# A change to a kernel

A Trainium2 kernel in Tile. Each change is traced through the code before it is run; then its result is given, and at the end why.

## The inputs

From the reference program:

~~~python
D_MODEL = 1024
BATCH = 1
SEQ = 1024
DEPTH = 1
ATTN_HEADS = 4
HEAD_DIM = 64
V_HEAD_DIM = 2 * HEAD_DIM
ATTN_WIDTH = ATTN_HEADS * V_HEAD_DIM
QK_WIDTH = ATTN_HEADS * 2 * HEAD_DIM
ROT_DIM = HEAD_DIM // 4
ROPE_THETA = 500000.0
Q_BLOCK = 128
LAMBDA_INIT_SCALE = 0.1
SSM_WIDTH = D_MODEL // 2
SSM_GROUP = 16
SSM_GROUPS = SSM_WIDTH // SSM_GROUP
SSM_STATE = 64
DT_MIN = 1e-3
DT_MAX = 1e-1
EPS = 1e-6
IN_SIZES = (QK_WIDTH, QK_WIDTH, ATTN_WIDTH, ATTN_WIDTH, SSM_WIDTH, SSM_WIDTH, D_MODEL, D_MODEL)
IN_WIDTH = sum(IN_SIZES)
IN_OFFSETS = tuple(int(o) for o in np.cumsum(IN_SIZES)[:-1])
kernel_name = "hybrid_diffattn_s5_encoder_block"
~~~

The reference program's inputs, by name, type and shape:

~~~text
x: float32 [1, 1024, 1024]
c: float32 [1, 1024]
positions: int32 [1, 1024]
w_ada: float32 [1, 1024, 3072]
b_ada: float32 [1, 3072]
g_pre: float32 [1, 1024]
w_in: float32 [1, 1024, 5120]
lam_qk: float32 [1, 4, 64]
g_subln: float32 [1, 128]
ssm_lam_re: float32 [1, 2, 32, 64]
ssm_lam_im: float32 [1, 2, 32, 64]
ssm_log_dt: float32 [1, 2, 32]
ssm_b_re: float32 [1, 2, 32, 64, 16]
ssm_b_im: float32 [1, 2, 32, 64, 16]
ssm_c_re: float32 [1, 2, 32, 16, 64]
ssm_c_im: float32 [1, 2, 32, 16, 64]
ssm_d: float32 [1, 512]
w_glu: float32 [1, 512, 512]
b_glu: float32 [1, 512]
w_up_attn: float32 [1, 512, 1024]
w_up_ssm: float32 [1, 512, 1024]
w_out: float32 [1, 1024, 1024]
g_final: float32 [1024]
~~~

## The kernel

This version passes the check below. Parts that the changes do not touch are left out, as marked.

~~~python
import math
from collections import deque
from contextlib import ExitStack
import concourse.bass as bass
import concourse.tile as tile
from concourse import mybir
from concourse._compat import with_exitstack
F32 = mybir.dt.float32
F32R = mybir.dt.float32r
I32 = mybir.dt.int32
AF = mybir.ActivationFunctionType
ALU = mybir.AluOpType
# ... lines 13 to 15 left out
P = 128
D = 1024
S = 1024
KD = D // P
T = 8
# ... lines 21 to 62 left out
):
    nc = tc.nc
    V, A, G, PE, SP = nc.vector, nc.scalar, nc.gpsimd, nc.tensor, nc.sync
# ... lines 66 to 71 left out
    def sub(o, a, b, e=None):
        tt(o, a, b, ALU.subtract, e)
    def ts(o, a, s1, s2, op0, op1=None, e=None):
        if op1 is None:
            (e or V).tensor_scalar(out=o, in0=a, scalar1=s1, scalar2=None, op0=op0)
        else:
            (e or V).tensor_scalar(out=o, in0=a, scalar1=s1, scalar2=s2, op0=op0, op1=op1)
    def stt(o, a, s, b, op0, op1):
        V.scalar_tensor_tensor(out=o, in0=a, scalar=s, in1=b, op0=op0, op1=op1)
    def act(o, i, f, **kw):
        A.activation(out=o, in_=i, func=f, **kw)
    def f32(ap):
        return ap.bitcast(F32)
    def split(hi, lo, src, lo_eng=None):
        act(hi, src, AF.Copy)
        sub(lo, src, f32(hi), lo_eng)
    pp = ctx.enter_context(tc.tile_pool(name="pp", bufs=1, side="left"))
    ps_mm = ctx.enter_context(tc.tile_pool(name="ps_mm", bufs=2, space=PSUM, side="left"))
    dr = ctx.enter_context(tc.tile_pool(name="dr", bufs=1, space=DRAM))
    cst = pp.tile([P, C_W], F32, name="cst")
    ident = cst[:, C_ID:C_ID + P]
    ones = pp.tile([P, 1], F32, name="ones")
    cols = pp.tile([P, 48], F32, name="cols")
    lamc = pp.tile([P, 1], F32, name="lamc")
    silc = pp.tile([P, KD], F32, name="silc")
    CC, CG, CB, CBG, CSUB = 0, 8, 16, 40, 44
    ud = dr.tile([512, S], F32, name="ud")
    yd = dr.tile([512, S], F32, name="yd")
    kd = dr.tile([8, P, 240], F32, name="kd")
    zsd = dr.tile([4, P, S], F32, name="zsd")
    gsd = dr.tile([8, P, S], F32, name="gsd")
    pad = dr.tile([8, P, S], F32, name="pad")
    ofd = dr.tile([4, P, S], F32, name="ofd")
    gad = dr.tile([8, P, S], F32, name="gad")
    zad = dr.tile([4, P, S], F32, name="zad")
    gd = dr.tile([1, D], F32, name="gd")
    w0 = w_in[0]
    OQ, OK, OV, OZA, OU, OZS, OGA, OGS = 0, 512, 1024, 1536, 2048, 2560, 3072, 4096
    GA1 = 3
    YF, YA, YB, YC, YL = 10.5, 2.6, 4.6, 2.8, 3.0
    NPE = (3, 4, 2, 1, 0, 0, 0, 1)
    WN = 16
    plan = []
    for b in range(4):
        plan.append((w0, OU + b * P, 8))
    for b in range(4):
        plan.append((w0, OZS + b * P, 8))
    for b in range(4):
        plan.append((w0, OZA + b * P, 8))
    for m in range(8):
        plan.append((w0, OGS + m * P, 8))
    for m in range(GA1):
        plan.append((w0, OGA + m * P, 8))
    for n in range(2):
        plan.append((w_glu[0], n * 2 * P, 4))
    for m in range(4):
        plan.append((w_up_ssm[0], m * 2 * P, 4))
    for o in (OQ, OK, OV):
        plan.append((w0, o, 8))
    for h in range(1, 4):
        for o in (OQ, OK, OV):
            plan.append((w0, o + h * P, 8))
    for m in range(GA1, 8):
        plan.append((w0, OGA + m * P, 8))
    for m in range(4):
        plan.append((w_up_attn[0], m * 2 * P, 4))
    w_state = {"load": 0, "split": 0, "get": 0, "eng": V}
    w_raw, w_hl = {}, {}
    def w_load(t=None):
        i = w_state["load"]
        if i >= len(plan):
            return
        src, c0, k = plan[i]
        n = 8 * P // k
        if t is None:
            t = pp.tile([P, 8 * P], F32, tag="wr", bufs=2, name="wr")
        SP.dma_start(out=t[:].rearrange("p (k n) -> p k n", k=k), in_=src[:, c0:c0 + n].rearrange("(k p) n -> p k n", p=P))
        w_raw[i] = t
        w_state["load"] += 1
    def w_split():
        i = w_state["split"]
        if i >= len(plan):
            return
# ... lines 155 to 161 stand in the diff
    def w_get(c0=None):
        i = w_state["get"]
        assert c0 is None or plan[i][1] == c0, (i, plan[i][1], c0)
        while w_state["load"] <= i:
            w_load()
        while w_state["split"] <= i:
            w_split()
        w_state["get"] += 1
        return w_hl.pop(i)
    def w_ahead():
        i = w_state["get"]
        while w_state["split"] <= min(i, len(plan) - 1):
            while w_state["load"] <= w_state["split"]:
                w_load()
            w_split()
        while w_state["load"] <= min(i + 1, len(plan) - 1):
            w_load()
    def unit(c0, K, rh, rl, evac, pool=None, w=None, off=0, ahead=True):
        wh, wl = w or w_get(c0)
        for hf in range(2):
            ps = (pool or ps_mm).tile([P, 512], F32, tag="mm", name="mm")
            sl = slice(hf * 512, hf * 512 + 512)
            n = 0
            for k in range(K):
                for a, r in ((wh, rh), (wh, rl), (wl, rh)):
                    PE.matmul(out=ps, lhsT=a[:, k, off:off + P], rhs=r[:, k, sl], start=(n == 0), stop=(n == 3 * K - 1))
                    n += 1
                if ahead and hf == 0 and k == 0:
                    w_ahead()
                yield 0.66
            evac(hf, sl, ps)
    def unit_pair(c0, rh, rl, evacs, pool=None):
        w = w_get(c0)
        for b in range(2):
            yield from unit(c0, 4, rh, rl, evacs[b], pool, w, b * P, b == 0)
    def run_all(g):
        for _ in g:
            pass
    def drive(main, fill):
        budget = 0.0
        for q in main:
            budget += q or 0.1
            while budget > 0:
                w = next(fill, None)
                if w is None:
                    budget = 0.0
                else:
                    budget -= w
    def chain(*gs):
        for g in gs:
            yield from g
    def rr_merge(*gs):
        gs = list(gs)
        while gs:
            for g in list(gs):
                if next(g, gs) is gs:
                    gs.remove(g)
                else:
                    yield 0.1
    def rsqrt_gen(pool, ss, n, scale, tg, res):
        v = pool.tile([P, n], F32, tag=tg + "v", name="rqv")
        i = pool.tile([P, n], I32, tag=tg + "i", name="nri")
        y = pool.tile([P, n], F32, tag=tg + "y", name="nry")
        t = pool.tile([P, n], F32, tag=tg + "t", name="nrt")
        res.append(y)
        ts(v, ss, scale, EPS, ALU.mult, ALU.add)
        yield
        ts(i, v[:].bitcast(I32), 1, None, ALU.logical_shift_right)
        yield
        ts(y[:].bitcast(I32), i, -1.0, float(0x5F3759DF), ALU.mult, ALU.add)
        yield
        for _ in range(3):
            mul(t, y, y)
            yield
            stt(t, t, -0.5, v, ALU.mult, ALU.mult)
            yield
            stt(y, t, 1.5, y, ALU.add, ALU.mult)
            yield
    def exp_precise(pool, dst, src, n, tg="ex"):
        xc = pool.tile([P, n], F32, tag=tg + "0", name="ex0")
# ... lines 242 to 308 left out
    def cmul(o_r, o_i, ar, ai, br, bi, t, e=None):
# ... lines 310 to 312 left out
        sub(o_r, o_r, t, e)
        mul(t, ai, br, e)
        add(o_i, o_i, t, e)
    def limit(g, n):
        for _ in range(n):
            if next(g, g) is g:
# ... lines 319 to 322 left out
    def startup():
# ... lines 324 to 326 left out
        xq = tc.alloc_tile_pool(name="xq", bufs=1, side="right")
# ... lines 328 to 343 left out
        def load_x(t):
            xt.append(xq.tile([P, D], F32, tag="x", bufs=T, name="x"))
            SP.dma_start(out=xt[t], in_=xv[t])
        def load_wa(k):
# ... lines 348 to 350 left out
            for a in range(2):
                SP.dma_start(out=w[:, :, a], in_=wav[:, :, a * D + k * P:a * D + k * P + P])
        SP.dma_start(out=cst, in_=cst_in)
# ... lines 354 to 374 left out
        for q in range(4):
            G.dma_start(out=dd[32 * q:32 * q + 32], in_=dv[q].partition_broadcast(32))
        G.dma_start(out=lq, in_=lam_qk[0].partition_broadcast(P))
# ... lines 378 to 388 left out
        def params_copy():
            pr_["pr"] = pr = sm("pr", 3)
            V.tensor_copy(out=pr, in_=pr_.pop("ps")[:, 0:96].rearrange("p (a g) -> p a g", a=3))
# ... lines 392 to 412 left out
        def csq(o_r, o_i, i_r, i_i, t):
# ... lines 414 to 417 left out
            sub(o_r, o_r, t)
            yield
        def grow(tab, n, m, t):
# ... lines 421 to 428 left out
            sub(o_r, o_r, t[0][:, 0:n])
            add(o_i, o_i, t[1][:, 0:n])
            yield
        def seed(tab, m):
            G.memset(tab[:, 0, 0], 1.0)
            G.memset(tab[:, 1, 0], 0.0)
# ... lines 435 to 438 left out
        def params_b():
            mag, sn, co, lr, li, den = (small[k] for k in ("mag", "sn", "co", "lr", "li", "den"))
            are, aim = sb("are"), sb("aim")
# ... lines 442 to 445 left out
            def coef():
# ... lines 447 to 455 left out
                sub(ci, ci, t1)
# ... lines 457 to 474 left out
            def e_pow():
                cur = (co, sn)
                t0 = sb("et0")
                for q in range(8):
# ... lines 479 to 481 left out
                    if q >= 2:
                        es.append(nxt)
                    if q == 1:
                        half.append(nxt)
# ... lines 486 to 507 left out
            def f_gen():
# ... lines 509 to 515 left out
                sub(fi, fi, t1)
# ... lines 517 to 521 left out
            mul(dd, dd, bc(cst[:, C_EYE:C_EYE + 16], 1, [P, 8, 16]), G)
            yield
        def put_tabs():
# ... lines 525 to 527 left out
            act(wt[0:64], small["wn"][0:64], AF.Copy)
            act(wt[64:P], small["wn"][64:P, :, ::-1, :], AF.Copy)
            yield 4.0
            for dst, nm in ((rb, "rbn"), (ra, "ran")):
                src = small[nm]
                act(dst[:, 0], src[:, 0], AF.Copy)
                act(dst[0:64, 1], src[0:64, 1], AF.Copy)
                act(dst[64:P, 1], src[64:P, 1], AF.Copy, scale=-1.0)
                yield 0.1
            tabs.update(wt=wt, rb=rb, ra=ra)
        def lam_gen():
# ... lines 539 to 547 left out
            sub(lamc, le[:, 1:2], le[:, 0:1])
# ... lines 549 to 553 left out
        def params_c():
# ... lines 555 to 557 left out
            for i, (bsrc, csrc) in enumerate(((b_re, c_re), (b_im, c_im))):
                SP.dma_start(out=bn[i], in_=bsrc[0].rearrange("d g p h -> g d (p h)"))
                for d in range(2):
                    SP.dma_start(out=cn[i][:, :, d, :], in_=csrc[0, d].rearrange("(t g) h p -> (g h) t p", t=4))
# ... lines 562 to 564 left out
            G.memset(bz, 0.0)
            yield 4.0
            for i in range(2):
# ... lines 568 to 571 left out
                act(bs[:, i], ps[:].rearrange("p (h g) -> p h g", h=16), AF.Copy)
# ... lines 573 to 576 left out
                act(bc_[:, i, :, :, 1], ps[:].rearrange("p (g h) -> p g h", h=16), AF.Copy)
# ... lines 578 to 580 left out
        def params_d():
# ... lines 582 to 592 left out
            for i in range(2):
                for d in range(2):
                    act(bz[64 * d:64 * d + 64, i, :, d, :], bb[64 * d:64 * d + 64, i].rearrange("p h g -> p g h"), AF.Copy,
# ... lines 596 to 621 left out
        def h_sc(k):
            ps = hps.pop(k)
# ... lines 624 to 658 left out
        def turn(t, k4):
# ... lines 660 to 667 left out
        def ev(t, k4, e):
            o, i = xnT[:, k4 * 4:k4 * 4 + 4, t * P:t * P + P], pss.pop((t, k4))[:].rearrange("p (k j) -> p k j", k=4)
            if e is V:
                V.tensor_copy(out=o, in_=i)
            else:
                act(o, i, AF.Copy)
# ... lines 674 to 677 left out
        def w_hi(i):
            wu[i] = [w_tile(i, "h")]
            act(wu[i][0], w_raw[i], AF.Copy)
        def w_lo(i):
            wu[i].append(w_tile(i, "l"))
            sub(wu[i][1], w_raw.pop(i), f32(wu[i][0]))
            if i < 3:
                w_state["split"] = w_state["get"] = max(i + 1, w_state["get"])
            else:
                w_hl[i] = tuple(t[:].rearrange("p (k n) -> p k n", k=8) for t in wu[i])
                w_state["split"] = i + 1
        hid = {}
        def h_hi(k, hf):
# ... lines 691 to 693 left out
            s, sl = hsc[k], slice(hf * 512, hf * 512 + 512)
# ... lines 695 to 699 left out
        def h_full(k):
            s = hsc.pop(k)
            act(xnT[:, k, :], xnT[:, k, :], AF.Identity, scale=s[:, 1:2], bias=s[:, 0:1])
        def h_lo(k):
            sub(hid["hl"][:, k, :], xnT[:, k, :], f32(hid["hh"][:, k, :]))
# ... lines 705 to 730 left out
        RG = [slice(0, 2), slice(2, 4), slice(4, 6), slice(6, 8)]
        ENG = {"V": V, "A": A}
        steps = {
            "q": sq, "i": silu_c, "a": lambda g: rs_act(RG[g]), "v": lambda g: run_all(rs_vec(RG[g])), "s": scale, "t": turn,
# ... lines 735 to 739 left out
        for s in START.split():
# ... lines 741 to 745 left out
        def u_evac(b):
            t = pp.tile([P, S], F32, tag="stg", bufs=2, name="uT")
            def f(hf, sl, ps):
                tv = t[:].rearrange("p (t j) -> p t j", t=T)[:, 4 - 4 * hf:8 - 4 * hf]
                act(tv[:, ::-1], ps[:].rearrange("p (t j) -> p t j", t=4), AF.Copy)
                if hf == 1:
                    SP.dma_start(out=ud[b * P:b * P + P, :], in_=t)
            return f
        for b in range(3):
            ev = u_evac(b)
            for hf in range(2):
                ev(hf, slice(hf * 512, hf * 512 + 512), upd[b, hf])
        st.release()
        def rest():
            w_state["eng"] = V
            sp2.append(tc.alloc_tile_pool(name="sp2", bufs=1, side="right"))
            s2p.append(tc.alloc_tile_pool(name="s2", bufs=1, side="right"))
            pc = params_c()
            yield next(pc)
# ... lines 765 to 770 left out
    def side_angles(rq):
        pi = rq.tile([P, T], I32, name="pi")
        pf = rq.tile([P, T], F32, name="pf")
        SP.dma_start(out=pi, in_=positions[0].rearrange("(j t) -> j t", t=T))
# ... lines 775 to 783 left out
    def ssm_main(t, ye):
# ... lines 785 to 789 left out
        def outer(o_r, o_i, br, bi, wr, wi, tmp):
            mul(o_r, br, wr)
            mul(tmp, bi, wi)
            sub(o_r, o_r, tmp)
# ... lines 794 to 796 left out
        def stage_a(i):
            g = slice(4 * i, 4 * i + 4)
# ... lines 799 to 806 left out
        def stage_rot(i):
            g = slice(4 * i, 4 * i + 4)
# ... lines 809 to 815 left out
        def stage_r(i):
# ... lines 817 to 819 left out
            act(rt, bc(r8[:, 4 * i:4 * i + 4], 2, [P, 4, P]), AF.Copy)
            G.memset(rt[0:64, :, 0:1], 0.0)
            G.memset(rt[64:P, :, P - 1:P], 0.0)
            for q in range(2):
                f = rr[:, q].rearrange("p g a b -> p g (a b)")
                act(f[:, :, 0:64][:, :, ::-1], f[:, :, 64:P], AF.Copy, scale=1.0 - 2.0 * q)
            d["rt"] = rt
        def stage_u(i):
            ut = hb.tile([P, 4, P], F32, tag="ut", bufs=2, name="ut")
            for q in range(4):
                r0 = (4 * i + q) * 16
                SP.dma_start(out=ut[:, q, :], in_=ud[r0:r0 + 16, :].rearrange("h (t j) -> t h j", t=T))
            st_[i]["ut"] = ut
        def stage_b(i):
# ... lines 834 to 836 left out
            for q in range(2):
# ... lines 838 to 840 left out
                act(gt[:, q], ps[:].rearrange("p (c q) -> p c q", c=4), AF.Copy)
            d.update(gt=gt)
        def stage_k(i):
# ... lines 844 to 853 left out
            act(kf[:, P:240], kp[:, 16:P], AF.Copy)
# ... lines 855 to 857 left out
            SP.dma_start(out=kd[i], in_=kf)
            m = hb.tile([P, 4, P], F32, tag="m", bufs=2, name="m")
            for c4 in range(4):
                src = kd[i, 32 * c4:32 * c4 + 16, :]
                SP.dma_start(out=m[:, c4, :], in_=toeplitz(src))
# ... lines 863 to 869 left out
        def stage_c(i):
# ... lines 871 to 885 left out
            sub(wv[:, 1], wv[:, 1], t1)
# ... lines 887 to 902 left out
        def stage_d(i):
            d = st_.pop(i)
# ... lines 905 to 912 left out
            sub(z[:, 1], z[:, 1], t1)
            return d, z
        def stage_e(i, d, z):
# ... lines 916 to 923 left out
            act(ys, yp, AF.Copy if i < NH - 1 else AF.Gelu_apprx_tanh)
            for c4 in range(4):
                r0 = (4 * i + c4) * 16
                SP.dma_start(out=yd[r0:r0 + 16, :].rearrange("h (t j) -> t h j", t=T), in_=ys[:, c4, :])
        NH = 8
        w_state["eng"] = V
        ang = side_angles(yep)
        next(ang)
# ... lines 932 to 945 left out
        for i in range(NH):
# ... lines 947 to 957 left out
            if prev is not None:
                stage_e(*prev)
            if i in (3, 5, 7):
                SP.dma_start(out=ye[:, (i - 3) // 2], in_=yd[(i - 3) // 2 * P:(i - 1) // 2 * P, :])
# ... lines 962 to 977 left out
    def side_evac(dst, m, func):
        t = pp.tile([P, S], F32, tag="stg", bufs=2, name="side")
        scale = 0.5 if func == AF.Tanh else 1.0
        def f(hf, sl, ps):
            act(t[:, sl], ps, func, scale=scale)
            if hf == 1:
                SP.dma_start(out=dst[m], in_=t)
# ... lines 985 to 1000 left out
    def side_prep(rq, ps2):
        xs = rq.tile([P, 2, T, 2, 64], F32, name="xs")
        G.memset(xs[:, 0], 1.0)
        G.memset(xs[:, 1], 0.0)
        wg = {}
        def load_wg(kk):
            if kk < KD:
                wg[kk] = rq.tile([P, D], F32, tag="wg", bufs=4, name="wg")
                SP.dma_start(out=wg[kk], in_=w_ada[0, kk * P:kk * P + P, 2 * D:3 * D])
        bg = rq.tile([1, D], F32, name="bg")
        SP.dma_start(out=bg, in_=b_ada[0, 2 * D:3 * D].unsqueeze(0))
# ... lines 1012 to 1033 left out
        for kk in range(KD):
            w = wg.pop(kk)
# ... lines 1036 to 1046 left out
        for hf in range(2):
            ps = ps2.tile([1, 512], F32, tag="tp", bufs=2, name="gp")
            PE.matmul(out=ps, lhsT=ones, rhs=acc[:, hf * 512:hf * 512 + 512], start=True, stop=True)
            act(gr[:, hf * 512:hf * 512 + 512], ps, AF.Copy, scale=0.5)
            yield
        SP.dma_start(out=gd, in_=gr)
    SB, SC = 4, 4
    def s2_main():
# ... lines 1055 to 1059 left out
        def load_g(m):
            if m < 8:
                gts[m] = yp.tile([P, S], F32, tag="gt", bufs=3, name="gt")
                SP.dma_start(out=gts[m], in_=gsd[m])
        yq = tc.alloc_tile_pool(name="yq", bufs=1, side="right")
        yh = yq.tile([P, 4, S], F32R, name="yh")
        yl = yq.tile([P, 4, S], F32R, name="yl")
        zts = {}
        def load_z(n):
            if n < 4:
                zts[n] = yq.tile([P, S], F32, tag="zt", bufs=2, name="zt")
                SP.dma_start(out=zts[n], in_=zsd[n])
        co = yp.tile([P, T * 8], F32, name="cos")
        sn = yp.tile([P, T * 8], F32, name="sin")
        yp.tile([P, 120], F32, name="pad")
        G.tensor_copy(out=co, in_=rt["co"])
        G.tensor_copy(out=sn, in_=rt["sn"])
        rt.update(co=co, sn=sn)
        t = yq.tile([P, S], F32, name="yt")
        for r in range(2):
            SP.dma_start(out=t[64 * r:64 * r + 64], in_=yd[3 * P + 64 * r:3 * P + 64 * r + 64, :])
        yield 2.0
        for b in range(3):
            split(yh[:, b], yl[:, b], ye[:, b])
            yield 1.5
        load_z(0)
        load_z(1)
        act(t[0:64], t[0:64], AF.Gelu_apprx_tanh)
        split(yh[:, 3], yl[:, 3], t)
        yield 1000.0
        def glu_ev(n):
            def ev(hf, sl, ps):
                zt = zts[n]
                sg = yq.tile([P, 512], F32, tag="sg", bufs=2, name="sg")
                mul(zt[:, sl], zt[:, sl], (ye[:, n] if n < 3 else t)[:, sl])
                act(sg, ps, AF.Sigmoid, bias=cols[:, CBG + n:CBG + n + 1])
                mul(sg, sg, zt[:, sl])
                split(y2h[:, n, sl], y2l[:, n, sl], sg)
                if hf == 1:
                    load_z(n + 2)
            return ev
        for n in range(0, 4, 2):
            for q in unit_pair(n * P, yh, yl, [glu_ev(n), glu_ev(n + 1)]):
                yield q
            if n == 0:
                for m in range(3):
                    load_g(m)
        yq.release()
        yep.release()
        p2 = tc.alloc_tile_pool(name="p2", bufs=1, side="left")
        cosT = p2.tile([P, S], F32, name="cosT")
        sinT = p2.tile([P, S], F32, name="sinT")
        rt.update(p2=p2, cosT=cosT, sinT=sinT)
        yg = tc.alloc_tile_pool(name="yg", bufs=1, side="right")
        prep = side_prep(yg, ps2)
        pts = {}
        def up_ev(m):
            def ev(hf, sl, ps):
                gt = gts[m]
                if hf == 0:
                    pts[m] = yg.tile([P, S], F32, tag="pt", bufs=2, name="pt")
                stt(pts[m][:, sl], gt[:, sl], 1.0, ps, ALU.add, ALU.mult)
                if hf == 1:
                    A.dma_start(out=pad[m], in_=pts[m])
                    load_g(m + 3)
            return ev
        for m in range(0, 8, 2):
            for q in unit_pair(m * P, y2h, y2l, [up_ev(m), up_ev(m + 1)]):
                next(prep, None)
                yield q
        run_all(prep)
        yg.release()
        yp.release()
        ps2.release()
    drive(s2_main(), s1_fill)
    p2, cosT, sinT = rt["p2"], rt["cosT"], rt["sinT"]
    po = tc.alloc_tile_pool(name="po", bufs=1, side="right")
    p3 = tc.alloc_tile_pool(name="p3", bufs=1, side="right")
    ps3 = tc.alloc_tile_pool(name="ps_3", bufs=1, space=PSUM, side="right")
    heads = {}
    pend = deque()
    def pop():
        if pend:
            pend.popleft()()
    def flush():
        while pend:
# ... lines 1146 to 1151 stand in the diff
                pop()
            yield q
    def rope_unit(c0, scale, h, finish):
        t = {}
        def ev(hf, sl, ps):
            if hf == 0:
                t["q"] = p3.tile([P, S], F32R, tag="ta", bufs=2, name="rq")
            tq = t["q"]
            lo = tq
            q = f32(tq[:, sl])
            e = V if h == 0 else G
            act(q, ps, AF.Copy, scale=scale)
            def turn():
                sh = p3.tile([P, 512], F32, tag="tb", name="rs")
                V.stream_shuffle(out=sh, in_=q, mask=ROPE_SWAP)
                mul(sh, sh, sinT[:, sl], e)
                mul(q, q, cosT[:, sl], e)
                add(q, q, sh, e)
            def cut():
                if hf == 0:
                    t["h"] = p3.tile([P, S], F32R, tag="tc", name="rh")
                hi = t["h"]
                act(hi[:, sl], q, AF.Copy)
# ... lines 1175 to 1183 stand in the diff
        heads.setdefault(h, {})["qq"] = qq
        def finish(hi, lo, sl):
            for cc in range(2):
                for r, t in enumerate((hi, lo)):
                    SP.dma_start(out=f32(qq[64 * r:64 * r + 64, cc, sl]), in_=f32(t[64 * cc:64 * cc + 64, sl]))
            heads[h]["q_done"] = True
            if h == 0 and sl.start == 0:
                turn_q(0)
        yield from rope_unit(OQ + h * P, 0.125, h, finish)
    def prep_k(h):
        kk = p3.tile([P, 2, S], F32R, tag="kk", bufs=2, name="kk")
        heads[h].update(kk=kk)
        def finish(hi, lo, sl):
            for cc in range(2):
                for r, t in enumerate((hi, lo)):
                    SP.dma_start(out=f32(kk[64 * r:64 * r + 64, cc, sl]), in_=f32(t[64 * cc:64 * cc + 64, sl]))
        yield from rope_unit(OK + h * P, 1.0, h, finish)
    qb_t = {}
    def turn_q(p):
        h, q = divmod(p, 4)
        if h > 3:
            return
        qq = heads[h]["qq"]
        assert heads[h].get("q_done")
        qb_t[p] = qb = p3.tile([P, 2, 256], F32R, tag="qb", bufs=2, name="qb")
        tok = slice(q * 256, q * 256 + 256)
        for r in range(2):
            SP.dma_start(out=f32(qb[64 * r:64 * r + 64]), in_=f32(qq[64 - 64 * r:P - 64 * r, :, tok]))
    def prep_v(h):
        vt = p3.tile([P, S], F32, tag="tv", name="vt")
        heads[h]["vt"] = vt
        def ev(hf, sl, ps):
            act(vt[:, sl], ps, AF.Copy)
        yield from unit(OV + h * P, 8, hh, hl, ev)
    def make_v(h):
        vt = heads[h].pop("vt")
        vh = p3.tile([P, 8, P], F32R, tag="vh", name="vh")
        vl = p3.tile([P, 8, P], F32R, tag="vl", name="vl")
        for hf in range(2):
            ps = ps3.tile([P, 4, P], F32, tag="tp", bufs=2, name="tp")
            for k in range(4):
                PE.transpose(ps[:, k, :], vt[:, (hf * 4 + k) * P:(hf * 4 + k + 1) * P], ident)
            split(vh[:, hf * 4:hf * 4 + 4], vl[:, hf * 4:hf * 4 + 4], ps)
        heads[h].update(vh=vh, vl=vl)
    def load_za(h):
        heads[h]["of"] = pp.tile([P, S], F32, tag="stg", bufs=2, name="of")
        SP.dma_start(out=heads[h]["of"], in_=zad[h])
    def s3_fill():
        for h in range(1, 4):
            yield from prep_q(h)
            yield from prep_k(h)
            yield from prep_v(h)
        yield from lazy_units([(OGA + m * P, gad, m, AF.Tanh) for m in range(GA1, 8)])
    e_t, wt_t = {}, {}
    def qk(g):
# ... lines 1239 to 1245 stand in the diff
        tb = slice(i % 2 * P, i % 2 * P + P)
        nm = po.tile([P, 2], F32, tag="nm", bufs=2, name="nm")
        zz = po.tile([P, 2], F32, tag="zz", bufs=2, name="zz")
        es = []
        for cc in range(2):
            sc = ps3.tile([P, S], F32, tag="sc", bufs=2, name="sc")
            for hf in range(2):
                sl = slice(hf * 512, hf * 512 + 512)
                PE.matmul(out=sc[:, sl], lhsT=H["qq"][:, cc, tok], rhs=H["kk"][:, cc, sl], start=True, stop=False)
                PE.matmul(out=sc[:, sl], lhsT=qb_t[g // 2][:, cc, tb], rhs=H["kk"][:, cc, sl], start=False, stop=True)
            V.tensor_reduce(out=nm[:, cc:cc + 1], in_=sc, axis=AX.X, op=ALU.max, negate=True)
            e = p3.tile([P, S], F32, tag="e", bufs=4, name="e")
            act(e, sc, AF.Exp, bias=nm[:, cc:cc + 1], accum_out=zz[:, cc:cc + 1])
            es.append(e)
        e_t[g] = (es, zz)
        if g % 2 == 0:
            turn_q(g // 2 + 1)
    def mix(g):
        h, i = divmod(g, 8)
        es, zz = e_t[g]
        r = heads[h]["zr"][:, i]
        w = po.tile([P, 1], F32, tag="wm", bufs=2, name="wm")
        V.reciprocal(out=r, in_=zz)
        stt(w, r[:, 1:2], zz[:, 0:1], lamc, ALU.mult, ALU.mult)
        stt(es[0], es[1], w[:, 0:1], es[0], ALU.mult, ALU.add)
        e_t[g] = es[0]
    def transpose_w(g):
        p, s = divmod(g, 2)
        if s == 0:
            wt_t[p] = (p3.tile([P, 8, 256], F32R, tag="wth", name="wth"),
                       p3.tile([P, 8, 256], F32R, tag="wtl", name="wtl"))
        wh, wl = wt_t[p]
        e = e_t.pop(g)
        for hf in range(2):
            ps = ps3.tile([P, 4, P], F32, tag="tp", bufs=2, name="tp")
            for k in range(4):
                kt = hf * 4 + k
                PE.transpose(ps[:, k, :], e[:, kt * P:kt * P + P], ident)
            split(wh[:, hf * 4:hf * 4 + 4, s * P:s * P + P], wl[:, hf * 4:hf * 4 + 4, s * P:s * P + P], ps)
    def pv(p):
        h, q = divmod(p, 4)
        H = heads[h]
        wh, wl = wt_t.pop(p)
        ps = ps3.tile([P, 512], F32, tag="tp", bufs=2, name="pv")
        n = 0
        for kt in range(8):
            for a, r in ((H["vh"], wh), (H["vh"], wl), (H["vl"], wh)):
                PE.matmul(out=ps[:, 0:256], lhsT=a[:, kt, :], rhs=r[:, kt, :], start=(n == 0), stop=(n == 23))
                n += 1
        act(H["o"][:, q * 256:q * 256 + 256], ps[:, 0:256], AF.Copy)
    def o_turn(h):
        H = heads[h]
        o = H["o"]
        H["on"] = on = o[:].rearrange("p (t e) -> p t e", t=8)
        for hf in range(2):
            ps = ps3.tile([P, 4, P], F32, tag="tp", bufs=2, name="tp")
            for k in range(4):
                PE.transpose(ps[:, k, :], o[:, (hf * 4 + k) * P:(hf * 4 + k + 1) * P], ident)
            act(on[:, hf * 4:hf * 4 + 4], ps, AF.Copy)
    def o_norm(h, e=G, big=None):
# ... lines 1306 to 1312 stand in the diff
                jk = p3.tile([P, 512], F32, tag="tb", name="sq")
            else:
# ... lines 1315 to 1322 stand in the diff
        res = []
        for n, _ in enumerate(rsqrt_gen(po, ss, 8, 1.0 / P, "o", res)):
            if n % 3 == 2:
                yield
        rs = res[0]
        mul(rs, rs, zr[:, :, 0])
        mul(on, on, bc(rs[:], 2, [P, 8, P]), e)
        yield
    def o_back(h):
        H = heads.pop(h)
        on, of = H["on"], H["of"]
        pss = []
        for hf in range(2):
            ps = ps3.tile([P, 512], F32, tag="tp", bufs=2, name="tp")
            for k in range(4):
                PE.transpose(ps[:, k * P:k * P + P], on[:, hf * 4 + k, :], ident)
            pss.append(ps)
        for hf, ps in enumerate(pss):
            sl = slice(hf * 512, hf * 512 + 512)
            stt(of[:, sl], ps, cols[:, CSUB:CSUB + 1], of[:, sl], ALU.mult, ALU.mult)
        return of
    def s3_main():
        run_all(with_pend(chain(prep_q(0), prep_k(0), prep_v(0)), 1))
        flush()
        make_v(0)
# ... lines 1348 to 1369 stand in the diff
            fa += FD * (1 - 2 * odd)
            if g < NG:
                qk(g)
            if 1 <= g <= NG:
                mix(g - 1)
            if g >= 3 and odd:
                pv((g - 3) // 2)
            spot(0, g)
            yield fa / 2
            spot(1, g)
            yield fa / 2
            if 1 <= g <= NG:
                transpose_w(g - 1)
# ... lines 1383 to 1391 stand in the diff
    op = tc.alloc_tile_pool(name="op", bufs=1, side="right")
    oh = op.tile([P, 4, S], F32R, name="oh")
    ol = op.tile([P, 4, S], F32R, name="ol")
    sgs, pts = {}, {}
    def load_m(m):
        if m < 8:
            sgs[m] = op.tile([P, S], F32, tag="sg", bufs=3, name="sga")
            SP.dma_start(out=sgs[m], in_=gad[m])
            pts[m] = op.tile([P, S], F32, tag="pt", bufs=3, name="pta")
            SP.dma_start(out=pts[m], in_=pad[m])
    def s3_tail():
        o_turn(3)
        load_za(3)
        norm = o_norm(3, V, op.tile([P, S], F32, tag="pt", bufs=3, name="sq2"))
        next(norm)
        ofl = []
# ... lines 1408 to 1413 stand in the diff
        for h in range(3):
            split(oh[:, h], ol[:, h], ofl[h])
            yield 3.0
        of = o_back(3)
        split(oh[:, 3], ol[:, 3], of)
        yield 1000.0
    drive(s3_tail(), fill3)
    ps3.release()
    hpq[1].release()
    hpq[0].release()
    mp = tc.alloc_tile_pool(name="mp", bufs=1, side="left")
    ps4 = tc.alloc_tile_pool(name="ps_4", bufs=1, space=PSUM, side="right")
    mh = mp.tile([P, 8, S], F32R, name="mh")
    ml = mp.tile([P, 8, S], F32R, name="ml")
    wq = tc.alloc_tile_pool(name="wq", bufs=1, side="left")
    class Pool4:
        @staticmethod
        def tile(*a, **k):
            k["tag"] = "m4"
            return ps4.tile(*a, bufs=6, **k)
    wv = w_out[0].rearrange("(k p) n -> p k n", p=P)
    ov = out[0].rearrange("(j t) d -> t j d", t=T)
    xv = x[0].rearrange("(j t) d -> t j d", t=T)
    wo = []
    def load_wo(hf, pool):
        woh = pool.tile([P, 8, 512], F32R, name="woh")
        wol = pool.tile([P, 8, 512], F32R, name="wol")
        wo.append((woh, wol))
        raws = {}
        def load(j):
            if j < 4:
                raws[j] = wq.tile([P, 8 * P], F32, tag="wor", bufs=2, name="wor")
                SP.dma_start(out=raws[j][:].rearrange("p (k n) -> p k n", k=2),
                             in_=wv[:, 2 * j:2 * j + 2, hf * 512:hf * 512 + 512])
        load(0)
        load(1)
        for j in range(4):
            yield
            split(woh[:, 2 * j:2 * j + 2].rearrange("p k n -> p (k n)"),
                  wol[:, 2 * j:2 * j + 2].rearrange("p k n -> p (k n)"), raws[j])
            load(j + 2)
    wgen = load_wo(0, wq)
    late = []
    def merge_late():
        if late:
            m, sl = late.pop(0)
            split(mh[:, m, sl], ml[:, m, sl], pts[m][:, sl])
            if sl.start > 0:
                load_m(m + 3)
    def merge_ev(m):
        def ev(hf, sl, ps):
            sg, pt = sgs[m], pts[m]
            stt(sg[:, sl], sg[:, sl], 1.0, ps, ALU.add, ALU.mult)
            add(pt[:, sl], pt[:, sl], sg[:, sl], G if m < 7 else V)
            merge_late()
            late.append((m, sl))
        return ev
    for m in range(3):
        load_m(m)
    w_state["eng"] = V
    for m in range(0, 8, 2):
        for n, _ in enumerate(unit_pair(m * P, oh, ol, [merge_ev(m), merge_ev(m + 1)], Pool4)):
            if m == 0 and n == 12 or m in (2, 4) and n in (2, 10):
                next(wgen, None)
    merge_late()
    run_all(wgen)
    op.release()
    po.release()
    fp = tc.alloc_tile_pool(name="fp", bufs=1, side="right")
    xr = []
    for t in range(T):
        a = fp.tile([P, D], F32, tag="xr", bufs=T, name="xr")
        SP.dma_start(out=a, in_=xv[t])
        xr.append(a)
        if t == 0:
            gate = pp.tile([P, D], F32, tag="wh", bufs=2, name="gate")
            SP.dma_start(out=gate, in_=gd[0].partition_broadcast(P))
            wgen = load_wo(1, fp)
            next(wgen)
    gf = pp.tile([P, D], F32, tag="wl", bufs=2, name="gf")
    SP.dma_start(out=gf, in_=g_final.partition_broadcast(P))
# ... lines 1495 to 1508 left out
    def cut(t, hf, lo, n):
        ps = Pool4.tile([P, 512], F32, name="op")
        woh, wol = wo[hf]
        tok = slice(t * P, t * P + P)
        i = 0
        for k in range(8):
            for a, r in ((mh, woh), (mh, wol), (ml, woh)):
                PE.matmul(out=ps[:, 0:n], lhsT=a[:, k, tok], rhs=r[:, k, lo:lo + n], start=(i == 0), stop=(i == 23))
                i += 1
        return ps[:, 0:n]
# ... lines 1519 to 1529 left out
    def finish(t, rs):
        stt(xr[t], xr[t], rs, gf, ALU.mult, ALU.mult)
        SP.dma_start(out=ov[t], in_=xr[t])
    for t in range(T):
        part(t, slice(0, 512), cut(t, 0, 0, 512), 0)
        next(wgen, None)
        ts(cc[:, t:t + 1], sq[:, t, 0:1], 1.0 / D, EPS, ALU.mult, ALU.add)
    for t in range(T - 1):
        part(t, slice(512, D), cut(t, 1, 0, 512), 1)
        rs = inv(t, 1)
        if t < T - 2:
            finish(t, rs)
    t = T - 1
    mul(xg[:, 0:512], xr[t][:, 0:512], gf[:, 0:512], G)
    part(t, slice(512, 768), cut(t, 1, 0, 256), 1)
    finish(T - 2, rs)
    part(t, slice(768, D), cut(t, 1, 256, 256), 2,
# ... lines 1547 to 1549 left out
    act(xg[:, 0:512], xg[:, 0:512], AF.Copy, scale=rs)
    SP.dma_start(out=ov[t][:, 0:512], in_=xg[:, 0:512])
# ... lines 1552 to 1568 left out
def kernel(**inputs):
# ... lines 1570 to 1577 left out
    for name, a in named:
        arrays[f"in_{name}_dram"] = a
        args.append(nc.dram_tensor(f"in_{name}_dram", a.shape, _mybir.dt.from_np(a.dtype), kind="ExternalInput").ap())
    args.append(nc.dram_tensor("out_0_dram", (1, S, D), F32, kind="ExternalOutput").ap())
# ... lines 1582 to 1586 left out
~~~

## The check

Each version is built for the chip and then run in the instruction-level simulator with its race detector on. The run must end, and the outputs must be finite and agree with the reference within bounds. A version can fail by a data race, a semaphore race, a deadlock, NaN or inf, wrong values, a read of memory that it has not written, or a refusal by the build. The simulator fills memory that was never written with NaN and refuses most reads of bytes that still belong to an earlier tile. Tile gives a tile its slot at its first write; tiles of one tag take their slots in the order in which the code first writes them, while other ready work may be reordered; a deadlock over slots is found when the kernel is built. The race detector takes semaphore waits and drains, with what follows from them, as order. Queue order serves between TensorE's matmuls and transposes, except in the row-tile case below; on another engine it does not order a compute instruction's write after an earlier compute instruction's read, whatever the distance. It also counts as data races, when nothing orders them, two engines on one PSUM bank and 32-partition quadrant, reads included; two matmuls from different row tiles of one tiling mode into one bank and quadrant; and two Pool instructions in which different Q7 cores both read or both write the same 16 partitions, the cores being counted from each operand's start partition. A wait on an engine's compute instruction covers its earlier compute instructions. Most reads of SBUF or PSUM bytes last written under another tensor's name are refused, padding included.

## Change 1, to the kernel above

~~~diff
--- before.py
+++ after.py
@@ -155,7 +155,12 @@
         r = w_raw.pop(i)
         h = pp.tile([P, 8 * P], F32R, tag="wh", bufs=2, name="wh")
         l = pp.tile([P, 8 * P], F32R, tag="wl", bufs=2, name="wl")
-        split(h, l, r, w_state["eng"])
+        act(h, r, AF.Copy)
+        if w_state["eng"] is G:
+            for j in range(0, 8 * P, 512):
+                sub(l[:, j:j + 512], r[:, j:j + 512], f32(h[:, j:j + 512]), G)
+        else:
+            sub(l, r, f32(h))
         k = plan[i][2]
         w_hl[i] = tuple(t[:].rearrange("p (k n) -> p k n", k=k) for t in (h, l))
         w_state["split"] += 1
@@ -1146,6 +1151,15 @@
             pop()
     def skip():
         pass
+    def pop_turn():
+        while pend:
+            kind, fn = pend.popleft()
+            fn()
+            if kind == "turn":
+                break
+    def pop_cut():
+        if pend and pend[0][0] == "cut":
+            pend.popleft()[1]()
     def with_pend(g, every):
         for n, q in enumerate(g):
             if q is not None and n % every == 0:
@@ -1175,9 +1189,11 @@
                 sub(lo[:, sl], q, f32(hi[:, sl]), e)
                 if h == 0:
                     finish(hi, lo, sl)
-            pend.extend([turn, skip, skip, cut])
-            if hf == 1 and h > 0:
-                pend.append(lambda: finish(t["h"], lo, slice(0, S)))
+            def cut_all():
+                cut()
+                if hf == 1:
+                    finish(t["h"], lo, slice(0, S))
+            pend.extend([turn, skip, skip, cut] if h == 0 else [("turn", turn), ("cut", cut_all)])
         yield from unit(c0, 8, hh, hl, ev)
     def prep_q(h):
         qq = p3.tile([P, 2, S], F32R, tag="qq", bufs=2, name="qq")
@@ -1239,7 +1255,8 @@
         h, i = divmod(g, 8)
         H = heads[h]
         if i == 0:
-            flush()
+            while pend:
+                pop_turn()
             H["o"] = po.tile([P, S], F32, tag="o", bufs=2, name="o")
             H["zr"] = po.tile([P, 8, 2], F32, tag="zr", bufs=2, name="zr")
         tok = slice(i * P, i * P + P)
@@ -1306,7 +1323,6 @@
         H = heads[h]
         on, zr, o = H["on"], H["zr"], H["o"]
         ss = po.tile([P, 8], F32, tag="oss", name="oss")
-        z2 = po.tile([P, 8], F32, tag="wm", bufs=2, name="z2")
         for hf in range(2):
             sl = slice(hf * 512, hf * 512 + 512)
             if big is None:
@@ -1315,8 +1331,12 @@
                 jk = big[:, sl]
             act(jk, o[:, sl], AF.Square)
             yield
+            if hf == 1:
+                z2 = po.tile([P, 8], F32, tag="wm", bufs=2, name="z2")
             V.tensor_reduce(out=ss[:, 4 * hf:4 * hf + 4], in_=jk.rearrange("p (t e) -> p t e", t=4) if big is not None
                             else jk[:].rearrange("p (t e) -> p t e", t=4), axis=AX.X, op=ALU.add)
+            if hf == 0:
+                yield
         mul(z2, zr[:, :, 0], zr[:, :, 0])
         mul(ss, ss, z2)
         yield
@@ -1348,22 +1368,26 @@
         w_state["eng"] = G
         NG = 32
         gens = {}
+        STEPS = ((3, 2), (4, 0), (4, 2), (5, 0), (5, 1), (6, 0), (6, 1), (7, 0), (7, 1))
         def spot(s, g):
             h, i = divmod(g, 8)
-            if g < 8:
+            if 1 <= h < 4 and (i, s) in STEPS:
+                next(gens[h], None)
+            if s == 0:
+                pop_turn()
+            if s == 2 and i >= 5:
+                pop_cut()
+            if (i, s) == (0, 0) and h >= 2:
+                SP.dma_start(out=ofd[h - 2], in_=o_back(h - 2))
+            if not 1 <= h < 4:
                 return
-            if (i, s) == (2, 0) and h < 4:
+            if (i, s) == (2, 0):
                 make_v(h)
-            if (i, s) == (2, 1) and h < 4:
+            if (i, s) == (3, 1):
                 o_turn(h - 1)
                 gens[h] = o_norm(h - 1)
-            elif h in gens and next(gens[h], gens) is gens:
-                gens.pop(h)
-            if (i, s) == (5, 0):
+            if (i, s) == (7, 0):
                 load_za(h - 1)
-            if (i, s) == (6, 0):
-                assert h not in gens
-                SP.dma_start(out=ofd[h - 1], in_=o_back(h - 1))
         for g in range(NG + 2):
             fa, fb = (FA, FB) if g < 24 else (LA, LB)
             odd = g % 2
@@ -1383,9 +1407,9 @@
             yield fb / 2
             spot(2, g)
             yield fb / 2
-    FA, FB, FD = 3.1, 1.0, 1.0
+    FA, FB, FD = 3.2, 1.0, 1.0
     LA, LB = 2.45, 1.0
-    fill3 = with_pend(s3_fill(), 2)
+    fill3 = s3_fill()
     drive(s3_main(), fill3)
     p3.release()
     p2.release()
@@ -1408,6 +1432,7 @@
         for h in range(3):
             ofl.append(op.tile([P, S], F32, tag="sg", bufs=3, name="ofl"))
             SP.dma_start(out=ofl[h], in_=ofd[h])
+        next(norm)
         next(norm)
         yield 3.0
         run_all(norm)
~~~

### Trace

1. Hunks in order.
 - `w_split`: the low part on Pool is cut into two 512-column subtractions (tags `wr`, `wh`, `wl`).
 - New `pop_turn` and `pop_cut` work on `pend`.
 - `rope_unit`: heads above 0 queue `("turn", turn)` and `("cut", cut_all)` (tags `ta`, `tb`, `tc`).
 - `qk`: at i == 0 it drains with `pop_turn`.
 - `o_norm`: the `z2` tile() call moves (tag `wm`), and there is one more yield.
 - `spot`: new schedule. `o_turn` moves to (3,1), `load_za` to (7,0), and `o_back(h-2)` to (0,0).
 - `FA` becomes 3.2, and `fill3` has no `with_pend`.
 - Tail: one more `next(norm)`.

2. `w_split`. j takes 0 and 512, which covers all 1024 columns of `l` once. `r` is written by the load DMA and `h` by `act(h, r, AF.Copy)` just before. Pool reads and writes SBUF only. Both pieces start at partition 0, so every Q7 core stays on its own 16 partitions. The states `eng` shown are V and G, and the else arm runs on V. No gap in coverage.

3. Are bare functions and tuples ever mixed in `pend`? Head 0 queues bare functions, which are run by `with_pend(..., 1)` and then `flush()` before `fill3` is driven. After that only heads 1 to 3 queue, all tuples, and the consumers are `pop_turn` and `pop_cut`. At g=0 `while pend: pop_turn()` finds the queue empty. The body of `lazy_units` is left out; its printed use through `side_evac` queues nothing. Types agree.

4. Closures. `cut_all` uses `cut`, `hf` and `tq` of its own `ev` call. `t["h"]` is allocated by the hf 0 cut. FIFO order gives turn0, cut0, turn1, cut1, so the full-width `finish` comes after both halves of hi and lo are written. `q_done` is set there.

5. Is `q_done` set before `turn_q` asserts it? A fill unit has 16 yields of 0.66, 5.28 per half and 31.68 per head. The main budget is 5.2 for even g and 3.2 for odd g below 24: 5.2, 8.4, 13.6, 16.8, 22.0, 25.2, 30.4, 33.6 for g = 0 to 7.
 Head 1: q0 is evacuated past 5.28 (g=1) and q1 past 10.56 (second yield of g=2). k0 comes past 15.84 (g=3), and k1 past 21.12 (g=4).
 Pops: spot(0,2) takes turn q0; spot(0,3) takes cut q0 and turn q1; spot(0,4) takes cut q1 with finish, then turn k0; spot(0,5) takes cut k0 and turn k1; spot(2,5) takes cut k1. `turn_q(4)` is called by qk(6), and `q_done` dates from g=4. `qk(8)` needs kk(1), complete at g=5.

6. Head 2: q0 past 36.96 (g=8), q1 past 42.24 (g=10), k0 past 47.52 (first yield of g=11), k1 past 52.8 (g=12). Cut q1 runs at spot(0,12), before `turn_q(8)` at g=14. Cut k1 runs at spot(2,13).
 Head 3: q0 past 68.64 (g=16), q1 past 73.92 (g=17), k0 past 79.2 (g=18), k1 past 84.48 (first yield of g=20). Cut q1 runs at spot(0,19). At spot(0,20) only cut k0 is queued, and the loop ends on an empty deque. Turn k1 comes at spot(0,21) and cut k1 at spot(2,21). `turn_q(12)` is at g=22. The assertion holds for all three heads, and `pend` is empty well before `p3.release()`.

7. V parts end past 31.68 (g=7), 63.36 (g=14) and 95.04 (g=22), while `make_v(h)` runs at g=10, 18 and 26. `vh` has one slot, and pv of the last pair of head h-1 is at g=8h+1, before the rewrite at 8h+2.

8. Slots of `ta` (2): q(2) is first written at g=8, when q(1) (g=4) and k(1) (g=5) have both issued their last readers. k(2) at g=11 has a free slot; head 3 repeats this. `tc` (1): hi of k starts with cut k0, always after cut q1 and its DMAs in queue order. `qq` and `kk` (2 each): qq(2) is first written at g=12, and qq(0) was last read at g=7; kk(3) comes at g=21 and kk(1) ends at g=15. No later tile needs a slot whose last reader depends on it.

9. `tb` has one slot, shared by `sh` and `jk`. Can a turn fall between Square and reduce? The step at (3,2) writes jk0, and (4,0) issues reduce0 before `pop_turn` in the same `spot`, since `next(gens[h], None)` stands first. (4,2) writes jk1, and (5,0) reduces it, again before `pop_turn`. `pop_cut` runs only at i >= 5 and does not touch `tb`. The pairs are closed by that line order.

10. Count the generator. Yields: Square 0, reduce 0, Square 1, the `ss` product, then `rsqrt_gen` has 3 + 9 = 12 yields, giving n = 2, 5, 8, 11, then the final one after `mul(on, ...)`. That is 9, and `STEPS` has 9 entries, the last (7,1). gens[h] is made at (3,1), before its first use at (3,2). So `on` is fully scaled at g=8h+7, and `o_back(h-1)` follows at g=8h+8. `z2` is bound at hf 1 and first written straight after reduce1 with no yield between, so no `w` of `mix` slips in; either way both `wm` users are short-lived.

11. `o` (2 slots): pv(4h-1) completes o(h-1) at g=8h+1, and `o_turn` reads it at 8h+3. o(h+1) is first written at 8h+11, and o(h-1)'s last reader is at 8h+8. `zr`: zr(h+1) is first written in mix at 8h+9, and zr(h-1) is last read at 8h+7. Both rotate cleanly.

12. End of the heads: g=16, 24 and 32 call `o_back` for 0, 1 and 2. g=32 gives h=4, i=0, and this line stands before `if not 1 <= h < 4: return`. `load_za(2)` ran at g=31, so `H["of"]` exists. `heads.pop` removes entries no later line asks for. ofd[0..2] are all written before the tail loads them.

13. `stg` (2 slots): `of` lives from (7,0) to the next (0,0). Lazy side tiles start at g=23, one at a time, each leaving by its own DMA. At g=31 `of(2)` sits beside side 5, and it leaves through the ofd DMA at g=32. In the tail `of(3)` sits beside side 6, then side 7. One slot always turns over.

14. Tail: three `next(norm)` in all now reach Square 1, the point two reached before the extra yield. `big` gives jk disjoint halves, and `run_all` does the rest. PSUM `tp` users still allocate at most two tiles and evacuate them inside one function. pv(15) at g=33 precedes `o_turn(3)`.

15. Weighing: no fault is found on the printed lines. The riskiest new access is the `turn_q` read of `qq` at g = 6, 14 and 22, fed by a cut popped only once per g; spot(0,4), spot(0,12) and spot(0,19) close it through `finish`. Next is the shared `tb` slot, closed by `next(gens[h], None)` standing ahead of `pop_turn()`. The forecast is a pass, with some doubt left by the unseen body of `lazy_units`.

Verdict before the run: it passes the check (chance of passing: 88 in 100).

### Result

The version passed the check. It also gave the right result on a Trainium2 chip.

## Why change 1 passed

A near version deadlocked:

~~~text
DeadlockException: Deadlock detected!
Tile rs_5076 (needed by I-5077, InstStreamShuffle from kernel.py::1180) is waiting for a slot of tag 'tb' of pool 'p3' (bufs=1); all of that tag's slots are held by sq_5040.
If the tiles on a line above must be live at the same time, raise bufs= for their tag or give some of them another tag.
  line 1603, in kernel: with _tile.TileContext(nc) as tc:
~~~

From that version to this one:

~~~diff
--- before.py
+++ after.py
@@ -1324,5 +1324,4 @@
         on, zr, o = H["on"], H["zr"], H["o"]
         ss = po.tile([P, 8], F32, tag="oss", name="oss")
-        z2 = po.tile([P, 8], F32, tag="wm", bufs=2, name="z2")
         for hf in range(2):
             sl = slice(hf * 512, hf * 512 + 512)
@@ -1333,6 +1332,10 @@
             act(jk, o[:, sl], AF.Square)
             yield
+            if hf == 1:
+                z2 = po.tile([P, 8], F32, tag="wm", bufs=2, name="z2")
             V.tensor_reduce(out=ss[:, 4 * hf:4 * hf + 4], in_=jk.rearrange("p (t e) -> p t e", t=4) if big is not None
                             else jk[:].rearrange("p (t e) -> p t e", t=4), axis=AX.X, op=ALU.add)
+            if hf == 0:
+                yield
         mul(z2, zr[:, :, 0], zr[:, :, 0])
         mul(ss, ss, z2)
@@ -1366,7 +1369,9 @@
         NG = 32
         gens = {}
-        STEPS = ((3, 2), (4, 0), (5, 0), (5, 1), (6, 0), (6, 1), (7, 0), (7, 1))
+        STEPS = ((3, 2), (4, 0), (4, 2), (5, 0), (5, 1), (6, 0), (6, 1), (7, 0), (7, 1))
         def spot(s, g):
             h, i = divmod(g, 8)
+            if 1 <= h < 4 and (i, s) in STEPS:
+                next(gens[h], None)
             if s == 0:
                 pop_turn()
@@ -1382,6 +1387,4 @@
                 o_turn(h - 1)
                 gens[h] = o_norm(h - 1)
-            if (i, s) in STEPS:
-                next(gens[h], None)
             if (i, s) == (7, 0):
                 load_za(h - 1)
@@ -1430,4 +1433,5 @@
             ofl.append(op.tile([P, S], F32, tag="sg", bufs=3, name="ofl"))
             SP.dma_start(out=ofl[h], in_=ofd[h])
+        next(norm)
         next(norm)
         yield 3.0
~~~

The tight place is tag `tb`, one slot in `p3`, shared by `sh` in `turn` and `jk` in `o_norm`. Tags are first written in code order, so a `sh` written between a Square into `jk` and its `tensor_reduce` waits for a slot that only the later reduce frees. That decides the case because the kernel is traced under `tc.manual_schedule()`: VectorE keeps the written order, so the later reduce cannot pass the waiting shuffle; the message shows the slot wait.

In the near version `STEPS` ran after `pop_turn()`. `(3, 2)` wrote the first `jk`. At `(4, 0)`, `pop_turn()` came before the reduce. By recount, spot 0 of g=12 runs head 2's cut q1 and then turn k0. That step also wrote the second `jk`, held past `pop_turn()` at `(5, 0)`, where turn k1 follows. The message has `rs_5076`, needed by an `InstStreamShuffle`, waiting on `sq_5040`. The pair is likely turn k0 and the first `jk`, since ids do not name head or half.

The passing version places `next(gens[h], None)` ahead of `pop_turn()`. The new `if hf == 0:` yield ends `(4, 0)` after the first reduce. `(4, 2)` writes the second `jk`, and `(5, 0)` reduces it before its turn. Both changes are needed by trace; either alone was not run. Nine yields match nine `STEPS` entries.

The trace in hindsight. The forecast was right. Step 9 decided it: it asks whether a turn can fall between Square and reduce, and closes both halves by the order of `next(gens[h], None)` and `pop_turn()`. Step 10's count of nine yields against nine entries supports it. Step 15 ranks `tb` second, behind `qq`, but closes it with the right line. Recounting the budgets, pops and slot rotations gives the printed values. Step 13 rests on the left-out body of `lazy_units`, as does part of step 3. The pass settles that no slot deadlock and no failed `q_done` assertion arises in this build.

To carry over. When two users in separately scheduled generators share a one-slot tag, list every issue point between each user's first write and last read. Check that no yield leaves the tile held across a point where the other user is first written.
